# A change to a kernel

A Trainium2 kernel in Tile. Each change is traced through the code before it is run; then its result is given, and at the end why.

## The inputs

From the reference program:

~~~python
D_MODEL = 1024
BATCH = 1
SEQ = 512
DEPTH = 1
ATTN_HEADS = D_MODEL // 256
ATTN_HEAD_DIM = 64
ATTN_V_DIM = 2 * ATTN_HEAD_DIM
ATTN_QK_WIDTH = ATTN_HEADS * 2 * ATTN_HEAD_DIM
ATTN_V_WIDTH = ATTN_HEADS * ATTN_V_DIM
Q_BLOCK = 128
NEG_INF = -1e30
REL_BUCKETS = 32
REL_MAX_DISTANCE = 128
SSM_GROUP_CH = 16
SSM_WIDTH = D_MODEL // 2
SSM_GROUPS = SSM_WIDTH // SSM_GROUP_CH
SSM_STATE = 64
SSM_DT_MIN = 1e-3
SSM_DT_MAX = 1e-1
SSM_EIG_MAX_RE = -1e-4
N_BRANCHES = 2
SPLIT_Q = ATTN_QK_WIDTH
SPLIT_K = SPLIT_Q + ATTN_QK_WIDTH
SPLIT_V = SPLIT_K + ATTN_V_WIDTH
SPLIT_U = SPLIT_V + SSM_WIDTH
IN_WIDTH = SPLIT_U + N_BRANCHES * D_MODEL
MOE_GROUPS = 4
MOE_EXPERTS_PER_GROUP = 8
MOE_EXPERTS = MOE_GROUPS * MOE_EXPERTS_PER_GROUP
MOE_TOP_K = 2
MOE_D_FF = D_MODEL // 2
MOE_BLOCK = 256
NORM_EPS = 1e-6
SUBLN_EPS = 1e-5
kernel_name = 'hybrid_diffattn_s5_hiermoe_block'
~~~

The reference program's inputs, by name, type and shape:

~~~text
x: float32 [1, 512, 1024]
c: float32 [1, 1024]
w_ada: float32 [1, 1024, 6144]
b_ada: float32 [1, 6144]
norm1_g: float32 [1, 1024]
w_in: float32 [1, 1024, 4096]
rel_bias: float32 [32, 4]
lambda_q1: float32 [1, 64]
lambda_k1: float32 [1, 64]
lambda_q2: float32 [1, 64]
lambda_k2: float32 [1, 64]
subln_g: float32 [1, 128]
ssm_lambda_re: float32 [1, 32, 64]
ssm_lambda_im: float32 [1, 32, 64]
ssm_log_step: float32 [1, 32]
ssm_b_re: float32 [1, 32, 64, 16]
ssm_b_im: float32 [1, 32, 64, 16]
ssm_c_re: float32 [1, 32, 16, 64]
ssm_c_im: float32 [1, 32, 16, 64]
ssm_d: float32 [1, 32, 16]
w_glu: float32 [1, 512, 1024]
w_proj_attn: float32 [1, 512, 1024]
w_proj_ssm: float32 [1, 512, 1024]
w_out: float32 [1, 1024, 1024]
norm2_g: float32 [1, 1024]
w_router_group: float32 [1, 1024, 4]
b_router_group: float32 [1, 4]
w_router_expert: float32 [1, 4, 1024, 8]
b_router_expert: float32 [1, 4, 8]
w_expert_in: float32 [1, 32, 1024, 1024]
w_expert_out: float32 [1, 32, 512, 1024]
final_g: float32 [1024]
~~~

## The kernel

This version passes the check below. Parts that the changes do not touch are left out, as marked.

~~~python
import math
from contextlib import ExitStack
import concourse.bass as bass
import concourse.tile as tile
from concourse import mybir
from concourse._compat import with_exitstack
F32 = mybir.dt.float32
F32R = mybir.dt.float32r
BF16 = mybir.dt.bfloat16
I32 = mybir.dt.int32
AF = mybir.ActivationFunctionType
OP = mybir.AluOpType
AX = mybir.AxisListType
PSUM = bass.MemoryType.PSUM
DRAM = bass.MemoryType.DRAM
T, D = 512, 1024
KC = D // 128
NT = T // 128
NE = 32
CAP = 64
H = 4
NST = 16
MAGIC = 12582912.0
TWO_PI = 2.0 * math.pi
# ... lines 25 to 28 left out
LAMBDA_INIT = 0.8 - 0.6 * math.exp(-0.3 * 0)
SUBLN_EPS = 1e-5
LN2_HI = 0.693359375
LN2_LO = math.log(2.0) - LN2_HI
NWS = 4
NWH = 4
RING = 17
FA, FB = 3, 3
GIVE = [(), (), (0, ), (1, ), (2, 3), (4, ), (5, ), (6, 7)]
COL = {"c": 0, "bada": 8, "g1": 24, "subg": 32, "lre": 33, "lim": 49, "ls": 65, "dsk": 81, "ident": 85, "sel": 213}
NCOL = 217
CST = {"iota": 0, "ustr": 512, "tri": 640, "tri4": 704, "i64": 720, "tok": 784}
NCST = 792
def _ap(t, off, pat):
    a = t[:] if not isinstance(t, bass.AP) else t
    return bass.AP(tensor=a.tensor, offset=a.offset + off, ap=pat)
@with_exitstack
def hybrid_block(ctx: ExitStack, tc: tile.TileContext, x, cols, cst, ada_a, ada_b, b_rows, bc_rows, lamv, relb,
                 onehot, units, rw, rb, bpad, cpad, w_ein, w_eout, out, dbg=None):
    nc = tc.nc
    V, S, G, TE = nc.vector, nc.scalar, nc.gpsimd, nc.tensor
    dbg = dbg or {}
    def dump(name, t):
        if name in dbg:
            nc.sync.dma_start(dbg[name], t)
    per = ctx.enter_context(tc.tile_pool(name="per", bufs=1))
    psum = ctx.enter_context(tc.tile_pool(name="psum", bufs=1, space=PSUM))
    dram = ctx.enter_context(tc.tile_pool(name="dram", bufs=1, space=DRAM))
    def bank(i, shape=(128, 512), name=None):
        return psum.tile(list(shape), F32, tag=f"b{i}", name=name or f"bank{i}")
    p1 = ExitStack()
    late = p1.enter_context(tc.tile_pool(name="late", bufs=1))
    early = p1.enter_context(tc.tile_pool(name="early", bufs=1))
    mid = p1.enter_context(tc.tile_pool(name="mid", bufs=1))
    def t1(tag, shape, dt=F32, name=None):
        pool = late if tag[:-1] == "tmp" else mid if tag[:-1] in ("BT", "CT", "sgA", "xs") else early
        return pool.tile(list(shape), dt, tag=tag, name=name or tag)
    def tt(o, a, b, op, eng=None):
        return (eng or V).tensor_tensor(o, a, b, op=op)
    def ts(o, a, s1, op0, s2=None, op1=None, eng=None):
        (eng or V).tensor_scalar(o, a, s1, s2, op0=op0, **({"op1": op1} if op1 is not None else {}))
    def stt(o, a, s, b, op0, op1, **k):
        V.scalar_tensor_tensor(o, a, s, b, op0=op0, op1=op1, **k)
    def f32(a):
        return a.bitcast(F32)
    colt = per.tile([128, NCOL], F32, name="colt")
    nc.sync.dma_start(colt, cols)
    xs = [per.tile([128, D], F32, name=f"X{i}", tag=f"X{i}") for i in range(NT)]
    for i in range(NT):
        nc.sync.dma_start(xs[i], x[i * 128:(i + 1) * 128, :])
    cstt = per.tile([128, NCST], F32, name="cstt")
    ident = colt[:, COL["ident"]:COL["ident"] + 128]
    iota = cstt[:, 0:512]
    i64 = cstt[:, CST["i64"]:CST["i64"] + 64]
    def col(name, n=1, off=0):
        return colt[:, COL[name] + off:COL[name] + off + n]
    def const(name, v, dt=F32, shape=(128, 1)):
        t = per.tile(list(shape), dt, name=name)
        V.memset(t, v)
        return t
    eps6 = const("eps6", 1e-6)
    halfpi = const("halfpi", math.pi / 2)
    NU = 52
    wu, wst, gate1 = {}, {}, []
    def load(u):
        if u not in wst:
            wst[u] = late.tile([128, 1024], F32, tag="WS", bufs=NWS, name=f"ws{u}")
            nc.sync.dma_start(wst[u], units[u])
    def unit(u):
# ... lines 98 to 104 left out
        hi = mid.tile([128, 1024], F32R, tag="WH", bufs=NWH, name=f"wh{u}")
        lo = mid.tile([128, 1024], F32R, tag="WL", bufs=NWH, name=f"wl{u}")
# ... lines 107 to 110 left out
    def ahead(u):
        for v in range(u, min(u + 2, NU)):
            unit(v)
    def blk(b, n=1):
        if b % 8 == 0:
            ahead(b // 8)
        hi, lo = unit(b // 8)[(b % 8) // 4]
        o = 128 * (b % 4)
        return hi[:, o:o + 128 * n], lo[:, o:o + 128 * n]
    def mm3(o, w, xx, start, stop, w_first=True):
        wh, wl = w
        xh, xl = xx
        prs = ((wh, xh), (wh, xl), (wl, xh))
        for i, (a, b) in enumerate(prs):
            if not w_first:
                a, b = b, a
            TE.matmul(o, a, b, start=start and i == 0, stop=stop and i == 2)
    def mm3x(o, st, mv, start, stop):
        (sh, sl), (mh, ml) = st, mv
        for i, (a, b) in enumerate(((sh, mh), (sh, ml), (sl, mh))):
            TE.matmul(o, a, b, start=start and i == 0, stop=stop and i == 2)
    cact = early.tile([128, KC], F32, name="cact")
    S.activation(cact, col("c", 8), AF.Silu)
    c32 = early.tile([128, KC, 32], F32, name="c32")
    V.tensor_copy(c32, cact[:, :, None].to_broadcast([128, KC, 32]))
    def sl(t, i):
        return t[:, i]
    def pair(shape=(128, 2, 512), name="pair"):
        return psum.tile(list(shape), F32, tag="b23", name=name)
    def two(i, name):
        if i == 0:
            return [bank(0, name=name), bank(1, name=name)]
        t = pair(name=name)
        return [t[:, 0], t[:, 1]]
    prm = early.tile([128, 32, NST], F32, name="prm")
    names = ("lr", "st", "mag", "ang", "k", "r", "ar", "sn", "cs", "are", "aim", "fh", "fl", "f2h", "f2l", "den", "nr",
             "cor", "coi", "t0", "t1", "mag2", "a2r", "a2i", "er", "ei", "nei")
    P_ = {n: prm[:, i] for i, n in enumerate(names)}
    lre, lim, lst = col("lre", NST), col("lim", NST), col("ls", NST)
    ki = early.tile([128, NST], I32, name="ki")
    def exp_(o, v, k, r):
        ts(r, v, -87.0, OP.max, 88.0, OP.min)
        ts(k, r, 1.0 / math.log(2.0), OP.mult, MAGIC, OP.add)
        ts(k, k, -MAGIC, OP.add)
        stt(r, k, -LN2_HI, r, OP.mult, OP.add)
        stt(r, k, -LN2_LO, r, OP.mult, OP.add)
        ts(o, r, 1.0 / 5040, OP.mult)
        for f in (720, 120, 24, 6, 2, 1):
            stt(o, o, 1.0 / f, r, OP.add, OP.mult)
        ts(ki, k, 127.0, OP.add)
        ts(ki, ki, 23, OP.logical_shift_left)
        stt(o, o, 1.0, ki.bitcast(F32), OP.add, OP.mult)
    def params_a():
        p = P_
        ts(p["lr"], lre, -1e-4, OP.min)
        exp_(p["st"], lst, p["k"], p["t1"])
        tt(p["t0"], p["lr"], p["st"], OP.mult)
        exp_(p["mag"], p["t0"], p["k"], p["t1"])
        tt(p["ang"], lim, p["st"], OP.mult)
# ... lines 170 to 172 left out
        for _ in range(2):
# ... lines 174 to 212 left out
    def w32(a):
        return a[:, :, None].to_broadcast([128, NST, 32])
    def v32(a):
        return a.rearrange("p (t h) -> p t h", h=32)
    def rsqrt(o, v, tmp):
        ts(o.bitcast(I32), v.bitcast(I32), -0.5, OP.mult, 1597463007.0, OP.add)
        for _ in range(3):
            stt(tmp, o, -0.5, v, OP.mult, OP.mult)
            tt(tmp, tmp, o, OP.mult)
            stt(o, tmp, 1.5, o, OP.add, OP.mult)
    st4 = per.tile([128, 4, NT], F32, name="st4")
# ... lines 224 to 226 left out
        S.activation(scr, xs[i], AF.Square, accum_out=st4[:, 0, i:i + 1])
# ... lines 228 to 234 left out
    tx = [late.tile([128, 512], F32, tag="mag", bufs=2, name="tx") for i in range(2)]
    BT = [t1(f"BT{i}", [128, 2, 4, 128], name=f"BT{i}") for i in range(2)]
    CT = [t1(f"CT{i}", [128, 2, NST, 32], name=f"CT{i}") for i in range(2)]
    G0 = early.tile([128, 4, 32], F32, name="G0")
    def cmul(o_re, o_im, a_re, a_im, b_re, b_im, tmp):
        tt(o_re, a_re, b_re, OP.mult)
        tt(tmp, a_im, b_im, OP.mult)
        tt(o_re, o_re, tmp, OP.subtract)
        tt(o_im, a_re, b_im, OP.mult)
        tt(tmp, a_im, b_re, OP.mult)
        tt(o_im, o_im, tmp, OP.add)
    def load_bc():
        nc.sync.dma_start(bp, bpad)
        nc.sync.dma_start(CT[0].rearrange("p r t h -> p r (t h)"), cpad)
    def setup_b():
        cmul(v32(bb[0]), v32(bb[1]), w32(P_["cor"]), w32(P_["coi"]), v32(bp[:, 0]), v32(bp[:, 1]), v32(tx[0]))
        cmul(v32(abb[0]), v32(abb[1]), w32(P_["are"]), w32(P_["aim"]), v32(bb[0]), v32(bb[1]), v32(tx[0]))
    def setup_t():
        for i, e in enumerate((bb, abb)):
            for ri in range(2):
                ps = bank(6, name="bt")
                for c in range(4):
                    TE.transpose(ps[:, c * 128:(c + 1) * 128], e[ri][:, c * 128:(c + 1) * 128], ident)
                S.copy(BT[i][:, ri].rearrange("p c s -> p (c s)"), ps)
# ... lines 259 to 263 left out
        ps = bank(6, (128, 4, 32), name="g0")
# ... lines 265 to 272 left out
    def bT(a, c):
        return a[:, 4 * c:4 * c + 4][:, :, None].to_broadcast([128, 4, 128])
# ... lines 275 to 287 left out
        S.activation(sinT[c], ph, AF.Sin, scale=6.283185)
        stt(kk, ph, -1.0, ph, OP.mult, OP.max)
        S.activation(cosT[c], kk, AF.Sin, bias=halfpi, scale=-TWO_PI)
# ... lines 291 to 293 left out
    hh, hl = (per.tile([128, KC, T], F32R, tag=a, name=a) for a in ("hh", "hl"))
    def hT(k):
        return hh[:, k], hl[:, k]
    ADA_TAGS = [["sgA0", "sgA1", "xs0", "xs1"], [("k0", "k1"), ("k2", "k3"), ("v0", "v1"), ("v2", "v3")],
# ... lines 298 to 323 left out
    gsc = early.tile([128, 4, 2, 2], F32, name="gsc")
    def mod_quarter(cc):
# ... lines 326 to 332 left out
        row = early.tile([128, 128], F32, tag="mrow", name="mrow")
# ... lines 334 to 341 left out
    def xpose_x(k):
        xTp[k] = bank(7, name="xT")
        for i in range(NT):
            TE.transpose(xTp[k][:, i * 128:(i + 1) * 128], xs[i][:, k * 128:(k + 1) * 128], ident)
    def make_h(k):
        g = gsc[:, k // 2, 0, k % 2:k % 2 + 1]
        s_ = gsc[:, k // 2, 1, k % 2:k % 2 + 1]
        hf = late.tile([128, T], F32, tag="hf", bufs=2, name="hf")
        S.activation(hT(k)[0], xTp[k], AF.Identity, scale=g, bias=s_)
        S.activation(hf, xTp[k], AF.Identity, scale=g, bias=s_)
        tt(hT(k)[1], hf, f32(hT(k)[0]), OP.subtract)
    acc = two(0, "acc0") + two(1, "acc2") + [bank(m, name=f"acc{m}") for m in (4, 5)]
    def group0(k):
        for m in range(6):
            mm3(acc[m], blk(6 * k + m), hT(k), k == 0, k == KC - 1)
# ... lines 357 to 379 left out
    def q_evac(h, ps):
        qT[h] = t1(f"q{h}", [128, T])
        S.activation(qT[h], ps, AF.Copy, scale=0.125)
# ... lines 383 to 387 left out
    def abank(name="acc"):
        flip[0] ^= 1
        return bank(flip[0], name=name)
    def in_chunk(b0):
        ps = abank()
        for k in range(KC):
            mm3(ps, blk(b0 + k), hT(k), k == 0, k == KC - 1)
            tick()
        return ps
    def do_qk(m):
        ps = in_chunk(48 + 8 * m)
        if m < 2:
            q_evac(2 + m, ps)
        else:
            kT[m - 2] = t1(f"k{m - 2}", [128, T], name=f"kT{m - 2}")
            S.copy(kT[m - 2], ps)
    def do_v():
        ps = [bank(b, name="vps") for b in (0, 1, 5, 6)]
        for k in range(KC):
            xh, xl = hT(k)
            vw = blk(96 + 4 * k, 4)
            for i in range(NT):
                tk = slice(i * 128, (i + 1) * 128)
                mm3x(ps[i], (xh[:, tk], xl[:, tk]), vw, k == 0, k == KC - 1)
                tick()
        for i in range(NT):
            vt[i] = t1(f"v{i}", [128, T], name=f"vt{i}")
            S.copy(vt[i], ps[i])
    SGS = ["BT0", "BT1", "CT0", "CT1"]
    SGA = ["sgA0", "sgA1", "xs0", "xs1"]
    thA, thS = [None] * 4, [None] * 4
    def gate_steps(br, m):
        lst_, tg = ((thA, SGA[m // 2]), (thS, SGS[m // 2]))[br]
        ps = abank()
        for k in range(KC):
            mm3(ps, blk(128 + 64 * br + 8 * m + k), hT(k), k == 0, k == KC - 1)
            yield
        if m % 2 == 0:
            lst_[m // 2] = t1(tg, [128, 2, T], name=f"th{br}{m}")
        S.activation(lst_[m // 2][:, m % 2], ps, AF.Tanh, scale=0.5)
    ygh, ygl = [None] * 4, [None] * 4
    def sh4(a, jj):
        return a[:, 2 * jj:2 * jj + 2, None].to_broadcast([128, 2, 2, 128])
# ... lines 431 to 442 left out
        cs, sn = sh4(cosT[c], jj), sh4(sinT[c], jj)
# ... lines 444 to 450 left out
    def ssm_mag(c):
        mg = late.tile([128, 4, 128], F32, tag="mag", bufs=2, name="mag")
        V.tensor_copy(mg, bT(P_["mag2"], c))
        V.memset(mg[:, :, 0:1], 0.0)
        return mg
    def ssm_scan(c, zz, mg, a):
# ... lines 457 to 460 left out
        if a:
            it = early.tile([128, 4, 4], F32, tag="inj", bufs=2, name="inj")
# ... lines 463 to 469 left out
    def ssm_back(c, zz, x_, jj):
        m12 = t1("tmp0", [128, 2, 2, 2, 128], name="m12")
        m34 = t1("tmp1", [128, 2, 2, 2, 128], name="m34")
        cs, sn = sh4(cosT[c], jj), sh4(sinT[c], jj)
        r4, i4 = (z[:, :, 2 * jj:2 * jj + 2].rearrange("p a j b -> p j a b") for z in zz)
        tt(m12[:, 0], r4, cs, OP.mult)
        tt(m12[:, 1], i4, sn, OP.mult)
        tt(m34[:, 0], i4, cs, OP.mult)
        tt(m34[:, 1], r4, sn, OP.mult)
        for o, m, op in ((x_[0], m12, OP.subtract), (x_[1], m34, OP.add)):
            tt(o[:, 2 * jj:2 * jj + 2, 1:257].rearrange("p j (a b) -> p j a b", a=2), m[:, 0], m[:, 1], op)
    def ssm_states():
        x_ = [t1(f"xs{i}", [128, 4, 257], name="xri"[0:1] + "ri"[i]) for i in range(2)]
        for t in x_:
            V.memset(t[:, :, 0:1], 0.0)
        return x_
    def ssm_y(c, x_):
# ... lines 487 to 499 left out
        f = late.tile([128, T], F32, tag="hf", bufs=2, name="yf")
# ... lines 501 to 508 left out
    def ztiles(c):
        o = 2 * (c % 2)
        return [per.tile([128, 2, 4, 128], F32, tag=f"X{o + i}", name=f"z{i}") for i in range(2)]
# ... lines 512 to 547 left out
    mrd = dram.tile([4, D], F32, name="mrd")
    mvb = {}
    AD_TAGS = ["sgA0", "sgA1", "AD0"]
    def ada_unit(i):
# ... lines 552 to 556 left out
        for j in range(4):
            TE.matmul(mvb[r][32 * j:32 * j + 32], c32[:, k], st[:, 256 * j:256 * j + 256], start=k == 0, stop=k == KC - 1,
                      skip_group_check=True)
        if k == 7:
            mr = early.tile([128, 256], F32, tag="mr", name="mr")
            nc.sync.dma_start(mr, _ap(b_rows, r * D, [[256, 4], [0, 32], [1, 256]]))
            tt(mr, mvb[r], mr, OP.add)
            nc.sync.dma_start(mrd[r:r + 1].rearrange("o (j n) -> (o j) n", j=4), mr[0:128:32])
    oht = late.tile([33, 640], F32, tag="WS", bufs=NWS, name="oht")
    rbt = early.tile([33, H], F32, name="rbt")
    nc.sync.dma_start(oht, onehot)
    nc.sync.dma_start(rbt, relb)
    lamt = early.tile([128, 4, 64], F32, name="lamt")
    nc.sync.dma_start(lamt, _ap(lamv, 0, [[0, 128], [64, 4], [1, 64]]))
    tv = late.tile([4, 640], F32, tag="WS", bufs=NWS, name="tv")
    for j in range(2):
        ps = bank(5 + j, (4, 320), "tvp")
        TE.matmul(ps, rbt, oht[:, 320 * j:320 * j + 320], start=True, stop=True)
        S.copy(tv[:, 320 * j:320 * j + 320], ps)
    tvd = dram.tile([4, 640], F32, name="tvd")
    nc.sync.dma_start(tvd, tv)
    bsd = dram.tile([H, 128, T], F32, name="bsd")
    nc.sync.dma_start(bsd, _ap(tvd, 127, [[640, H], [-1, 128], [1, T]]))
    Bt = {}
    def bias_load(h):
        Bt[h] = t1(f"sin{h}", [128, T], name=f"B{h}")
        nc.sync.dma_start(Bt[h], bsd[h])
    lmt = per.tile([128, 8], F32, name="lmt")
# ... lines 585 to 587 left out
    S.activation(lmt[:, 2:4], lmt[:, 0:2], AF.Exp)
    stt(lmt[:, 4:5], lmt[:, 2:3], LAMBDA_INIT, lmt[:, 3:4], OP.add, OP.subtract)
    nlam = lmt[:, 5:6]
    ts(nlam, lmt[:, 4:5], -1.0, OP.mult)
    g08 = lmt[:, 6:7]
    ts(g08, col("subg"), 1.0 - LAMBDA_INIT, OP.mult)
    NSTEP, NSSM, NADA = 112, 30, 84
    steps = ssm_steps()
    done = [0]
    def tick():
        n = done[0]
        done[0] += 1
        if n >= NSTEP:
            return
        if (n + 1) * NSSM // NSTEP > n * NSSM // NSTEP:
            next(steps, None)
        if n < NADA and (n + 1) * 32 // NADA > n * 32 // NADA:
            ada_unit(n * 32 // NADA)
    for m in range(6):
# ... lines 607 to 609 left out
        for _ in gate_steps(0, m):
# ... lines 611 to 613 left out
    def attn_scores(h, qb):
        if qb == 0:
            r0s[h] = early.tile([128, 5 * NT], F32, tag="r0", bufs=2, name="r0")
        n = 128 * (qb + 1)
        pp = pps[h, qb] = per.tile([128, 2, T], F32, tag=f"X{qb}", name="pp")
        sm = early.tile([128, 8], F32, tag="sm", bufs=4, name="sm")
        ps = two(1, "sc")
        for m in range(2):
            r = slice(64 * m, 64 * m + 64)
            TE.matmul(ps[m][:, :n], qT[h][r, 128 * qb:128 * qb + 128], kT[h][r, :n], start=True, stop=True)
        for m in range(2):
            V.tensor_tensor_reduce(pp[:, m, :n], ps[m][:, :n], Bt[h][:, T - n:], 1.0, -3e38, OP.add, OP.max, sm[:, m:m + 1])
        ts(sm[:, 2:4], sm[:, 0:2], -1.0, OP.mult)
        for m in range(2):
            S.activation(pp[:, m, :n], pp[:, m, :n], AF.Exp, bias=sm[:, 2 + m:3 + m], accum_out=sm[:, 4 + m:5 + m])
        V.reciprocal(sm[:, 6:8], sm[:, 4:6])
        stt(sm[:, 7:8], sm[:, 4:5], sm[:, 7:8], nlam, OP.mult, OP.mult)
        stt(pp[:, 0, :n], pp[:, 1, :n], sm[:, 7:8], pp[:, 0, :n], OP.mult, OP.add)
        sms[h, qb] = sm
    def attn_turn(h, qb):
        tp = bank(7, (128, 4, 128), "wtp")
        for kb in range(qb + 1):
            TE.transpose(tp[:, kb], pps[h, qb][:, 0, 128 * kb:128 * kb + 128], ident)
        wTs[h, qb] = t1(f"tmp{qb % 2}", [128, NT, 128], name="wT")
        S.copy(wTs[h, qb][:, :qb + 1], tp[:, :qb + 1])
    def attn_values(h, qb):
        if qb == 0:
            pvs[h] = bank(4 + h % 2, (128, NT, 128), "pv")
            ofs[h] = late.tile([128, NT, 128], F32, tag="mag", bufs=2, name="of")
        r0 = r0s[h]
        for kb in range(qb + 1):
            TE.matmul(pvs[h][:, qb], wTs[h, qb][:, kb], vt[kb][:, 128 * h:128 * h + 128], start=kb == 0, stop=kb == qb)
        S.activation(ofs[h][:, qb], pvs[h][:, qb], AF.Copy, scale=sms[h, qb][:, 6:7])
        V.tensor_tensor_reduce(scr2, ofs[h][:, qb], ofs[h][:, qb], 1.0, 0.0, OP.mult, OP.add, r0[:, 4 + qb:5 + qb])
    def attn_norm(h):
        r0 = r0s[h]
        ts(r0[:, 4:8], r0[:, 4:8], 1.0 / 128, OP.mult, SUBLN_EPS, OP.add)
        rsqrt(r0[:, 8:12], r0[:, 4:8], r0[:, 12:16])
        for qb in range(NT):
            ts(ofs[h][:, qb], ofs[h][:, qb], r0[:, 8 + qb:9 + qb], OP.mult)
    def attn_out(h):
        tp = bank(6, (128, NT, 128), "otp")
        for qb in range(NT):
            TE.transpose(tp[:, qb], ofs[h][:, qb], ident)
        f = late.tile([128, T], F32, tag="hf", bufs=2, name="of")
        yah[h] = t1(f"q{h}", [128, T], F32R, name=f"yah{h}")
        yal[h] = t1(f"k{h}", [128, T], F32R, name=f"yal{h}")
        tpf = tp.rearrange("p a b -> p (a b)")
        S.activation(yah[h], tpf, AF.Copy, scale=g08)
        ts(f, tpf, g08, OP.mult)
        dump(f"o{h}", f)
        tt(yal[h], f, f32(yah[h]), OP.subtract)
    ysh, ysl = [None] * 4, [None] * 4
    def fill_steps():
# ... lines 668 to 670 left out
        for i in range(4):
            pl, pg = two(i % 2, "plg")
            for o, ps in ((0, pg), (4, pl)):
# ... lines 674 to 676 left out
                if ps is pg:
                    th = late.tile([128, T], F32, tag="mag", bufs=2, name="thg")
                    S.activation(th, pg, AF.Tanh, scale=0.5)
            f = late.tile([128, T], F32, tag="hf", bufs=2, name="ysf")
            stt(f, th, 1.0, pl, OP.add, OP.mult)
            dump(f"ysf{i}", f)
            ysh[i] = t1(f"v{i}", [128, T], F32R, name=f"ysh{i}")
            ysl[i] = t1(f"sin{i}", [128, T], F32R, name=f"ysl{i}")
            S.copy(ysh[i], f)
            tt(ysl[i], f, f32(ysh[i]), OP.subtract)
    fills = fill_steps()
    def fill(n):
        for _ in range(n):
            next(fills, None)
    scr2 = early.tile([128, 128], F32, name="scr2")
    seq = [(h, qb) for h in range(H) for qb in range(NT)]
    NA = len(seq)
    with tc.manual_schedule(engines={mybir.EngineType.PE}):
        for t in range(NA + 3):
# ... lines 696 to 705 left out
            if 1 <= t < NA + 1:
                attn_turn(*seq[t - 1])
            if t >= 4 and t % 4 == 2:
                attn_out(t // 4 - 1)
            fill(FB)
        for _ in fills:
            pass
    xs = [per.tile([128, D], F32, name=f"x1_{i}", tag=f"X{i}") for i in range(NT)]
    for i in range(NT):
        nc.sync.dma_start(xs[i], x[i * 128:(i + 1) * 128, :])
    gate1.append(t1("tmp0", [128, D], name="gate1"))
    g2s = t1("tmp1", [128, D], name="g2s")
    sh2 = [late.tile([128, T], F32, tag="mag", bufs=2, name=f"sh2{i}") for i in range(2)]
    gate2 = per.tile([128, D], F32, name="gate2")
    g2row = late.tile([128, D], F32, tag="WS", bufs=NWS, name="g2row")
    nc.sync.dma_start(g2row, _ap(bc_rows, 0, [[0, 128], [1, D]]))
    nc.sync.dma_start(gate1[0], _ap(mrd, 0, [[0, 128], [1, D]]))
    for q in range(2):
        nc.sync.dma_start(sh2[q], _ap(mrd, D + T * q, [[0, 128], [1, T]]))
    nc.sync.dma_start(g2s, _ap(mrd, 2 * D, [[0, 128], [1, D]]))
    nc.sync.dma_start(gate2, _ap(mrd, 3 * D, [[0, 128], [1, D]]))
    stt(g2s, g2s, 1.0, g2row, OP.add, OP.mult)
    mh, ml = (per.tile([128, NT, D], F32R, tag=a, name=b) for a, b in (("hh", "mh"), ("hl", "ml")))
    for i in range(4):
        m2s = []
        for m in (2 * i, 2 * i + 1):
# ... lines 732 to 742 left out
            dump(f"m2_{m}", m2)
            m2s.append(m2)
        for j in range(2):
            cs = slice(256 * i + 128 * j, 256 * i + 128 * j + 128)
            v = m2s[j].rearrange("p (i t) -> p i t", t=128)
            S.activation(mh[:, :, cs], v, AF.Copy, scale=0.5)
            stt(ml[:, :, cs], v, 0.5, f32(mh[:, :, cs]), OP.mult, OP.subtract)
    rwt = late.tile([128, KC, 36], F32, name="rwt")
    nc.sync.dma_start(rwt, rw)
    crow = late.tile([128, 36], F32, name="crow")
    nc.sync.dma_start(crow, _ap(rb, 0, [[0, 128], [1, 36]]))
    ubf = late.tile([128, 128], BF16, name="ubf")
    V.tensor_copy(ubf, cstt[:, CST["ustr"]:CST["ustr"] + 128])
    obf = per.tile([128, 128], BF16, name="obf")
    V.memset(obf, 1.0)
    Msum = [per.tile([128, NE], BF16, name=f"Ms{i}") for i in range(NT)]
    Rm = per.tile([128, NT, NE], F32, name="Rm")
    Cw = per.tile([128, NT, NE], F32, name="Cw")
    cwt = per.tile([128, NT, NE // 2, 6], F32R, name="cwt")
    nx = per.tile([128, NT, 8], F32, name="nx")
    La = per.tile([128, NT, 36], F32, name="La")
    rk32 = per.tile([128, NT, 4, 8], F32, name="rk32")
    oga = per.tile([128, NT, 4], F32, name="oga")
    zz = per.tile([128, 8, NT], F32, name="zz")
    e4 = per.tile([128, NT, 4], F32, name="e4")
    o1, o2 = (per.tile([128, NT, 32], F32, name=a) for a in ("o1", "o2"))
    Ma = per.tile([128, NT, 4, 8], BF16, name="Ma")
# ... lines 770 to 772 left out
    h2h, h2l, xg_ = ([None] * NT for _ in range(3))
    def n_(i, j):
        return nx[:, i, j:j + 1]
    def inv_norm(i, s_):
        v, y, t = n_(i, 4), n_(i, 5), n_(i, 6)
        S.activation(t, s_, AF.Sqrt, bias=eps6, scale=1.0 / D)
        ts(v, s_, 1.0 / D, OP.mult, 1e-6, OP.add)
        V.reciprocal(y, t)
        stt(t, y, -0.5, v, OP.mult, OP.mult)
        tt(t, t, y, OP.mult)
        stt(n_(i, 7), t, 1.5, y, OP.add, OP.mult)
        return n_(i, 7)
    def rank_of(rk, v, n, g, tri):
        sh_ = [128, g, n, n]
        gt = late.tile(sh_, BF16, tag=f"gt{n}", name="gt")
        eq = late.tile(sh_, BF16, tag=f"eq{n}", name="eq")
        vj, vi = v[:, :, None, :].to_broadcast(sh_), v[:, :, :, None].to_broadcast(sh_)
        tt(gt, vj, vi, OP.is_gt)
        tt(eq, vj, vi, OP.is_equal)
        tt(eq, eq, tri[:, None].to_broadcast(sh_), OP.mult)
        tt(gt, gt, eq, OP.add)
        V.tensor_reduce(rk, gt, axis=AX.X, op=OP.add)
    def x1_part(i, c0, n, ps):
        cs = slice(c0, c0 + n)
        tt(xs[i][:, cs], xs[i][:, cs], ps, OP.add)
        if c0 == 0:
            xg_[i] = late.tile([128, D], F32, tag="WS", bufs=NWS, name="xg")
        tt(xg_[i][:, cs], xs[i][:, cs], g2s[:, cs], OP.mult, eng=V if c0 else G)
        S.activation(ps, xs[i][:, cs], AF.Square, accum_out=n_(i, 1 if c0 else 0))
        if c0:
            tt(n_(i, 0), n_(i, 0), n_(i, 1), OP.add)
        if c0 + n == D:
            dump(f"x1_{i}", xs[i])
            inv_norm(i, n_(i, 0))
    def mtile(k, i):
        ks = slice(128 * k, 128 * k + 128)
        return mh[:, i, ks], ml[:, i, ks]
    turned, nturn, last = {}, [0], [None]
    def turn(src_, key):
        nturn[0] ^= 1
        tp = bank(7, (128, 4, 128), "h2tp") if nturn[0] else pair((128, 8, 128), "h2tp")
        n = src_.shape[1] // 128
        for k in range(n):
            TE.transpose(tp[:, k], src_[:, 128 * k:128 * k + 128], ident)
        turned[key] = late.tile([128, 4, 128], F32, tag="hf", bufs=2, name="h2T")
        S.copy(turned[key][:, :n], tp[:, :n])
    def logits(lp, key, c0, n):
        for k in range(n // 128):
            TE.matmul(lp, turned[key][:, k], rwt[:, c0 // 128 + k], start=k == 0, stop=k == n // 128 - 1,
                      skip_group_check=True)
    P0 = per.tile([128, NT, 2, CAP], F32R, name="P0")
    lp4 = bank(6, (128, NT + 1, 72), "lp4")
    lps = [lp4[:, i, :36] for i in range(NT + 1)]
    def stage_t(i, c0=0, n=T):
        turn(xg_[i][:, c0:c0 + n], (i, c0))
    def stage_l(i, c0=0, n=T):
        logits(lps[i], (i, c0), c0, n)
        L = La[:, i]
# ... lines 831 to 834 left out
        if c0 + n < D:
            return
        stt(L, L, n_(i, 7), crow, OP.mult, OP.add)
        dump(f"lg{i}", L)
        rank_of(rk32[:, i], L[:, 4:36].rearrange("p (g e) -> p g e", e=8), 8, 4, tri8)
        rk4 = late.tile([128, 1, 4], F32, tag="rk4", name="rk4")
        rank_of(rk4, L[:, None, 0:4], 4, 1, tri4)
        ts(oga[:, i], rk4[:, 0], 0.0, OP.is_equal)
        stt(Ma[:, i], rk32[:, i], 2.0, oga[:, i][:, :, None].to_broadcast([128, 4, 8]), OP.is_lt, OP.mult)
    def stage_h(i):
        h2f = xg_[i]
        h2h[i], h2l[i] = mh[:, i], ml[:, i]
        for q in range(2):
            cs = slice(512 * q, 512 * q + 512)
            stt(h2f[:, cs], h2f[:, cs], n_(i, 7), sh2[q], OP.mult, OP.add)
        for q in range(2):
            cs = slice(512 * q, 512 * q + 512)
            S.copy(h2h[i][:, cs], h2f[:, cs])
            tt(h2l[i][:, cs], h2f[:, cs], f32(h2h[i][:, cs]), OP.subtract, eng=G)
    def stage_r(i):
        M = Ma[:, i].rearrange("p g e -> p (g e)")
        rp = lp4[:, i, 36:68]
        TE.matmul(rp, ubf, M, start=True, stop=i == 0, skip_group_check=True)
        if i:
            TE.matmul(rp, obf, Msum[i - 1], start=False, stop=True, skip_group_check=True)
        stt(Rm[:, i], M, -1000.0, rp, OP.mult, OP.add)
        last[0] = tt(P0[:, i], i64[:, None, :].to_broadcast([128, 2, CAP]), Rm[:, i, 0:2, None].to_broadcast([128, 2, CAP]),
           OP.is_equal)
        if i:
            tt(Msum[i], Msum[i - 1], M, OP.add)
        else:
            V.tensor_copy(Msum[i], M)
    def xg_mm(xg, P, i):
        l = P[:, i].rearrange("p a b -> p (a b)")
        for q in range(2):
            for w, hx in enumerate((h2h, h2l)):
                TE.matmul(xg[q], l, hx[i][:, 512 * q:512 * q + 512], start=i == 0 and w == 0, stop=i == NT - 1 and w == 1)
    def weights():
        lg = La[:, :, 0:4]
        def z3(j, n):
            return zz[:, j][:, :, None].to_broadcast([128, NT, n])
        V.tensor_reduce(zz[:, 0], lg, axis=AX.X, op=OP.max)
        tt(e4, lg, z3(0, 4), OP.subtract)
        S.activation(e4, e4, AF.Exp)
        V.tensor_reduce(zz[:, 1], e4, axis=AX.X, op=OP.add)
        ogb = oga[:, :, :, None].to_broadcast([128, NT, 4, 8])
        stt(o1.rearrange("p t (g e) -> p t g e", e=8), rk32, 0.0, ogb, OP.is_equal, OP.mult)
        tt(o2, Ma2, o1, OP.subtract)
        for j, o in ((0, o1), (1, o2)):
            tt(Cw, La[:, :, 4:36], o, OP.mult)
            V.tensor_reduce(zz[:, 2 + j], Cw, axis=AX.X, op=OP.add)
        tt(zz[:, 4], zz[:, 3], zz[:, 2], OP.subtract)
        S.activation(zz[:, 4], zz[:, 4], AF.Exp)
        stt(zz[:, 5], zz[:, 4], 1.0, zz[:, 1], OP.add, OP.mult)
        V.reciprocal(zz[:, 6], zz[:, 5])
        tt(zz[:, 7], zz[:, 6], zz[:, 4], OP.mult)
        tt(o1, o1, z3(6, 32), OP.mult)
# ... lines 892 to 895 left out
        V.tensor_copy(hi, c4)
        tt(cwt[:, :, :, 1:4:2], c4, f32(hi), OP.subtract)
        V.tensor_copy(cwt[:, :, :, 4:6], cstt[:, CST["tok"]:CST["tok"] + 2 * NT].rearrange("p (t b) -> p t b", b=2)[
            :, :, None, :].to_broadcast([128, NT, NE // 2, 2]))
        cnt = bank(6, (128, NE), "cnt")
        TE.matmul(cnt, obf, Msum[NT - 1], start=True, stop=True)
        V.tensor_reduce(cf, cnt, axis=AX.X, op=OP.max)
        V.tensor_copy(ci, cf)
    cf = per.tile([128, 1], F32, name="cf")
    ci = per.tile([128, 1], I32, name="ci")
# ... lines 906 to 909 left out
    def stage_x(i):
        xg_mm(xg0, P0, i)
    t_, l_, r_, h_, x_ = stage_t, stage_l, stage_r, stage_h, stage_x
    beside = {(0, 4): [(t_, 0)], (0, 6): [(t_, 1)],
              (1, 0): [(l_, 0)], (1, 1): [(t_, 2)], (1, 2): [(l_, 1), (t_, 0, T)], (1, 4): [(t_, 3)],
              (1, 5): [(l_, 2), (l_, 0, T), (h_, 0)], (1, 7): [(l_, 3)],
              (2, 2): [(t_, 1, T)], (2, 4): [(r_, 0)], (2, 5): [(l_, 1, T), (h_, 1)],
              (3, 2): [(x_, 0)], (3, 4): [(t_, 2, T)], (3, 6): [(r_, 1)], (3, 8): [(l_, 2, T), (h_, 2)],
              (3, 12): [(t_, 3, T, 256)],
              (3, 15): [(x_, 1), (l_, 3, T, 256), (t_, 3, 768, 256), (r_, 2), (l_, 3, 768, 256), (h_, 3), (x_, 2), (r_, 3),
                        (x_, 3)]}
    with tc.manual_schedule(engines={mybir.EngineType.PE}):
# ... lines 922 to 931 left out
        for i in range(NT):
            ps = bank((5, 0, 1, 0)[i], name="po2")
            n = T if i < 3 else 256
            for s_ in range(KC * T // n):
                k, c0 = s_ % KC, n * (s_ // KC)
                if c0 and k == 0:
                    ps = bank(1, name="po2")
                mm3x(ps[:, c0:c0 + n], mtile(k, i), [w[:, c0:c0 + n] for w in unit(48 + k // 2)[k % 2]], k == 0, k == KC - 1)
                if k == KC - 1:
                    x1_part(i, T + c0, n, ps[:, c0:c0 + n])
                for f, *a in beside.get((i, s_), ()):
                    f(*a)
            if i == 0:
                xg0 = [bank(4 + q, name="xg") for q in range(2)]
    dump("Rm", Rm)
    p1.close()
    p2 = ctx.enter_context(tc.tile_pool(name="p2", bufs=1, reuse_waits="tile"))
    p2r = ctx.enter_context(tc.tile_pool(name="p2r", bufs=1, reuse_waits="tile"))
    NP = NE // 2
    ring = {}
    nring = [1]
    def slot(name):
        nring[0] += 1
        return p2r.tile([128, 2, D], F32, tag=f"r{nring[0] % RING}", name=name)
    def fetch(p):
        if p >= NP or p in ring:
            return
        r = []
        for q in range(6):
            for e in range(2):
                t = slot(f"w{p}_{q}_{e}")
                src_ = w_ein[2 * p + e, 256 * q:256 * q + 256] if q < 4 else w_eout[2 * p + e, 256 * (q - 4):256 * (q - 3)]
                nc.sync.dma_start(t, src_.rearrange("(k p) f -> p k f", p=128))
                r.append(t)
        ring[p] = r
    disp = {}
    def xpose(dst, src_, n, b):
        for q in range(0, n, 4):
            tp = bank(b + (q // 4) % 2, (128, 4, 128), "xtp")
            for k in range(4):
                TE.transpose(tp[:, k], src_[:, 128 * (q + k):128 * (q + k) + 128], ident)
            (S.copy if q else V.tensor_copy)(dst[:, q:q + 4], tp)
    def chosen(p):
        if p == 0:
            return P0
        P = p2.tile([128, NT, 2, CAP], F32R, tag="P", name="P")
        tt(P, i64[:, None, None, :].to_broadcast([128, NT, 2, CAP]),
           Rm[:, :, 2 * p:2 * p + 2, None].to_broadcast([128, NT, 2, CAP]), OP.is_equal)
        return P
    def rows_out(xg):
        xsb = p2.tile([128, D], F32, tag="xsb", name="xsb")
        for q in range(2):
            (S.copy if q else V.tensor_copy)(xsb[:, 512 * q:512 * q + 512], xg[q])
        return xsb
    def rows_turn(xsb):
        xT = p2.tile([128, KC, 128], F32, tag="xT", name="xT")
        xpose(xT, xsb, KC, 6)
        return xT
    def places(p, P):
        ix = bank(6, (128, 6), "ix")
        for i in range(NT):
            TE.matmul(ix, P[:, i].rearrange("p a b -> p (a b)"), cwt[:, i, p], start=i == 0, stop=i == NT - 1)
        ws = p2.tile([128, 8], F32, tag="ws", bufs=3, name="ws")
        V.tensor_copy(ws[:, 0:6], ix)
        for e in range(2):
            r = slice(64 * e, 64 * e + 64)
            tt(ws[r, 6:7], ws[r, 2 * e:2 * e + 1], ws[r, 2 * e + 1:2 * e + 2], OP.add)
        ts(ws[:, 7:8], ws[:, 4:5], -1.0, OP.add)
        PT = p2.tile([128, T], F32R, tag="PT", bufs=2, name="PT")
        ts(PT, iota, ws[:, 7:8], OP.is_equal)
        disp[p] = (None, ws, PT)
    def act(hid):
        a = p2.tile([128, 512], F32, tag="yf", name="sa")
        S.activation(a, hid[0], AF.Silu)
        tt(a, a, hid[1], OP.mult)
        return a
    def act_turn(a):
        hT_ = p2.tile([128, 4, 128], F32, tag="hT", name="hT")
        xpose(hT_, a, 4, 7)
        return hT_
    def weigh(p, yb):
        ys = []
        for q in range(2):
            if p < NP - 1:
                yf, yh, yl = (p2.tile([128, 512], t, tag=a, name=a) for a, t in (("yf", F32), ("yh", F32R), ("yl", F32R)))
            else:
                yf = p2r.tile([128, 2, D], F32, tag=f"r{q}", name="yf")[:, 0, :512]
                yh, yl = (p2r.tile([128, 2, D], F32R, tag=f"r{2 + 2 * j + q}", name="y")[:, 0, :512] for j in range(2))
            stt(yf, yb[q], disp[p][1][:, 6:7], gate2[:, 512 * q:512 * q + 512], OP.mult, OP.mult)
            S.copy(yh, yf)
            tt(yl, yf, f32(yh), OP.subtract)
            ys.append((yh, yl))
        return ys
    def give(p, ys, i, q, b):
        cs = slice(512 * q, 512 * q + 512)
        ps = bank(b, name="cb")
        for w in range(2):
            TE.matmul(ps, disp[p][2][:, 128 * i:128 * i + 128], ys[q][w], start=w == 0, stop=w == 1)
        tt(xs[i][:, cs], xs[i][:, cs], ps, OP.add)
    def overflow():
        cov = p2.tile([128, NT, NE], F32, tag="P", name="cov")
        ts(cov, Rm, CAP - 1000.0, OP.is_ge)
        tt(cov, cov, Cw, OP.mult)
        covd = dram.tile([NE, 128, NT], F32, name="covd")
        for i in range(NT):
            nc.sync.dma_start(covd[:, :, i].rearrange("e p -> p e"), cov[:, i])
        with tc.For_i(0, NE) as e:
            cv = p2.tile([128, NT], F32, tag="cv", name="cv")
            nc.sync.dma_start(cv, covd[bass.ds(e, 1)].rearrange("e p t -> p (e t)"))
            for i in range(NT):
                xsb = p2.tile([128, D], F32, tag="xsb", name="oxs")
                tt(xsb, f32(h2h[i]), f32(h2l[i]), OP.add)
                xT = p2.tile([128, KC, 128], F32, tag="xT", name="oxT")
                xpose(xT, xsb, KC, 6)
                hid = [bank(q, name="ohid") for q in range(2)]
                for kq in range(4):
                    w = slot("ow")
                    nc.sync.dma_start(w, w_ein[bass.ds(e, 1), 256 * kq:256 * kq + 256].rearrange("e (k p) f -> p (e k) f", p=128))
                    for kk in range(2):
                        k = 2 * kq + kk
                        for q in range(2):
                            TE.matmul(hid[q], xT[:, k], w[:, kk, 512 * q:512 * q + 512], start=k == 0, stop=k == KC - 1)
                hT_ = act_turn(act(hid))
                yb = [bank(4 + q, name="oyb") for q in range(2)]
                for fq in range(2):
                    w = slot("ow")
                    nc.sync.dma_start(w, w_eout[bass.ds(e, 1), 256 * fq:256 * fq + 256].rearrange("e (k p) f -> p (e k) f", p=128))
                    for kk in range(2):
                        f = 2 * fq + kk
                        for q in range(2):
                            TE.matmul(yb[q], hT_[:, f], w[:, kk, 512 * q:512 * q + 512], start=f == 0, stop=f == 3)
                for q in range(2):
                    cs = slice(512 * q, 512 * q + 512)
                    yf = p2.tile([128, 512], F32, tag="yf", name="oyf")
                    stt(yf, yb[q], cv[:, i:i + 1], gate2[:, cs], OP.mult, OP.mult)
                    tt(xs[i][:, cs], xs[i][:, cs], yf, OP.add)
    for i in range(2):
        p2r.tile([128, 2, D], F32, tag=f"r{i}", name="low")
    ctx.enter_context(tc.manual_schedule(engines={mybir.EngineType.SP, mybir.EngineType.PE}))
    fetch(0)
    fetch(1)
    xT = rows_turn(rows_out(xg0))
    P = P0
    ys = pend = None
    for p in range(NP):
        fetch(p)
        fetch(p + 1)
        if p:
            ys = weigh(p - 1, yb)
        hid = [bank(q, name="hid") for q in range(2)]
        for k in range(KC):
            for q in range(2):
                for e in range(2):
                    TE.matmul(hid[q][64 * e:64 * e + 64], xT[:, k, 64 * e:64 * e + 64],
                              ring[p][2 * (k // 2) + e][:, k % 2, 512 * q:512 * q + 512], start=k == 0, stop=k == KC - 1,
                              skip_group_check=True)
            if p:
                for n in GIVE[k]:
                    give(p - 1, ys, n % 4, n // 4, 4 + n % 2)
        a = act(hid)
        if p == 0:
            with tc.issue_after(last[0].ins):
                weights()
            places(0, P0)
        if p + 1 < NP:
            P = chosen(p + 1)
            xg = [bank(4 + q, name="xg") for q in range(2)]
            for i in range(NT):
                if i == 2:
                    hT_ = act_turn(a)
                xg_mm(xg, P, i)
            places(p + 1, P)
            xsb = rows_out(xg)
        else:
            hT_ = act_turn(a)
        yb = two(1, "yb")
        for f in range(4):
            for q in range(2):
                for e in range(2):
                    TE.matmul(yb[q][64 * e:64 * e + 64], hT_[:, f, 64 * e:64 * e + 64],
                              ring[p][8 + 2 * (f // 2) + e][:, f % 2, 512 * q:512 * q + 512], start=f == 0, stop=f == 3,
                              skip_group_check=True)
            if f == 0 and p + 1 < NP:
                xT = rows_turn(xsb)
    ov = nc.values_load(ci[0:1, 0:1], min_val=0, max_val=2 * T)
    with tc.If(ov > CAP):
        overflow()
    fg = slot("fg")[:, 0]
    nc.sync.dma_start(fg, _ap(bc_rows, D, [[0, 128], [1, D]]))
    def finish(i):
        fo = slot("fo")
        S.activation(fo[:, 1], xs[i], AF.Square, accum_out=n_(i, 2))
        r_ = inv_norm(i, n_(i, 2))
        stt(fo[:, 0], xs[i], r_, fg, OP.mult, OP.mult)
        nc.sync.dma_start(out[128 * i:128 * i + 128, :], fo[:, 0])
    ys = weigh(NP - 1, yb)
    for i in range(NT):
        for q in range(2):
            give(NP - 1, ys, i, q, (0, 1, 4, 5, 6, 7)[(2 * i + q) % 6])
        finish(i)
_INS = []
def _layout(inputs):
    import numpy as np
    g = {k: np.asarray(v) for k, v in inputs.items()}
    f = np.float32
    L = {}
    L["x"] = g["x"][0]
    wa = g["w_ada"][0].reshape(KC, 128, 6, 4, 256)
    ba = g["b_ada"][0].reshape(6, D)
    def colv(v):
        return v.reshape(-1, 128).T
    def states(v):
        return v.reshape(NST, 2, 64).transpose(1, 2, 0).reshape(128, NST)
    sel = np.zeros((128, 4), f)
    for j in range(4):
        sel[32 * j, j] = 1
    L["cols"] = np.concatenate([
        colv(g["c"][0]), colv(ba[1]), colv(ba[0]), colv(g["norm1_g"][0]), g["subln_g"][0][:, None],
# ... lines 1150 to 1155 left out
    L["cst"] = np.concatenate([
        np.tile(iot, (128, 1)), np.triu(np.ones((128, 128), f), 1),
        np.tile(np.tril(np.ones((8, 8), f), -1).reshape(1, 64), (128, 1)),
        np.tile(np.tril(np.ones((4, 4), f), -1).reshape(1, 16), (128, 1)), np.tile(iot[:64] - 1000, (128, 1)), tok], 1)
# ... lines 1160 to 1162 left out
    L["b_rows"] = ba[2:]
    L["bc_rows"] = np.stack([g["norm2_g"][0], g["final_g"]])
    L["lamv"] = np.stack([g["lambda_q1"][0], g["lambda_k1"][0], g["lambda_q2"][0], g["lambda_k2"][0]])
    L["relb"] = np.concatenate([g["rel_bias"], np.ones((1, H), f)], 0)
# ... lines 1167 to 1178 left out
    def kblocks(m):
        return [m[:, :, 128 * j:128 * j + 128].transpose(0, 1, 2) for j in range(m.shape[2] // 128)]
    blocks = []
    g0 = np.concatenate([u, q[:, :, :256]], 2)
    for kc in range(KC):
        for m in range(6):
            blocks.append(g0[kc, :, 128 * m:128 * m + 128])
    def bym(mat):
        for m in range(mat.shape[2] // 128):
            for kc in range(mat.shape[0]):
                blocks.append(mat[kc, :, 128 * m:128 * m + 128])
    bym(q[:, :, 256:])
    bym(k)
    for kc in range(KC):
        for j in range(4):
            blocks.append(v[kc, :, 128 * j:128 * j + 128])
    bym(ga)
    wg = g["w_glu"][0].reshape(4, 128, 1024)
    for m in range(4):
        for off in (512, 0):
            for kc in range(4):
                blocks.append(wg[kc, :, off + 128 * m:off + 128 * m + 128])
    pa = g["w_proj_attn"][0].reshape(4, 128, 1024)
    pss = g["w_proj_ssm"][0].reshape(4, 128, 1024)
    for m in range(8):
        for mat in (pa, pss):
            for kc in range(4):
                blocks.append(mat[kc, :, 128 * m:128 * m + 128])
    wo = g["w_out"][0].reshape(KC, 128, 1024)
    for half in range(2):
        for kc in range(KC):
            for j in range(4):
                blocks.append(wo[kc, :, 512 * half + 128 * j:512 * half + 128 * j + 128])
    L["units"] = np.stack(blocks).reshape(52, 8, 128, 128).transpose(0, 2, 1, 3).reshape(52, 128, 1024)
    r = np.concatenate([g["w_router_group"][0], g["w_router_expert"][0].transpose(1, 0, 2).reshape(D, NE)], 1)
# ... lines 1214 to 1216 left out
    cp = np.zeros((2, 2, 64, NST, 2, 16), f)
    for n_, (bm, cm) in enumerate((("ssm_b_re", "ssm_c_re"), ("ssm_b_im", "ssm_c_im"))):
        bb = g[bm][0].reshape(NST, 2, 64, 16)
        cc = g[cm][0].reshape(NST, 2, 16, 64)
        for j in range(2):
            bp[n_, j, :, :, j] = bb[:, j].transpose(1, 0, 2)
            cp[n_, j, :, :, j] = cc[:, j].transpose(2, 0, 1)
    L["bpad"] = bp.reshape(2, 128, 512).transpose(1, 0, 2)
    L["cpad"] = cp.reshape(2, 128, 512).transpose(1, 0, 2)
    L["w_ein"] = g["w_expert_in"][0]
    L["w_eout"] = g["w_expert_out"][0]
    return {k: np.ascontiguousarray(v) for k, v in L.items()}
def kernel(**inputs):
    import numpy as np
    import concourse.bacc as bacc
    from concourse.bass_utils import run_bass_kernel_spmd
    arrays = _layout(inputs)
    nc = bacc.Bacc("TRN2", target_bir_lowering=False, num_devices=1, dynamic_dma_scratch_size=1024)
    args = [nc.dram_tensor(k, a.shape, mybir.dt.from_np(a.dtype), kind="ExternalInput").ap() for k, a in arrays.items()]
    o = nc.dram_tensor("out", (T, D), F32, kind="ExternalOutput").ap()
    with tile.TileContext(nc, schedule_with_timeline_sim=True) as tc:
        hybrid_block(tc, *args, o)
    r = run_bass_kernel_spmd(nc, [arrays], core_ids=[0])
    return r.results[0]["out"].reshape(1, T, D)
~~~

## The check

Each version is built for the chip and then run in the instruction-level simulator with its race detector on. The run must end, and the outputs must be finite and agree with the reference within bounds. A version can fail by a data race, a semaphore race, a deadlock, NaN or inf, wrong values, a read of memory that it has not written, or a refusal by the build. The simulator fills memory that was never written with NaN and refuses most reads of bytes that still belong to an earlier tile. Tile gives a tile its slot at its first write; tiles of one tag take their slots in the order in which the code first writes them, while other ready work may be reordered; a deadlock over slots is found when the kernel is built.

## Change 1, to the kernel above

~~~diff
--- before.py
+++ after.py
@@ -960,7 +960,11 @@
         for q in range(6):
             for e in range(2):
                 t = slot(f"w{p}_{q}_{e}")
-                src_ = w_ein[2 * p + e, 256 * q:256 * q + 256] if q < 4 else w_eout[2 * p + e, 256 * (q - 4):256 * (q - 3)]
+                if q >= 4 and p == NP - 1:
+                    t = t.rearrange("p k (j c) -> p (k j) c", c=T)
+                    src_ = w_eout[2 * p + e, :, T * (q - 4):T * (q - 3)]
+                else:
+                    src_ = w_ein[2 * p + e, 256 * q:256 * q + 256] if q < 4 else w_eout[2 * p + e, 256 * (q - 4):256 * (q - 3)]
                 nc.sync.dma_start(t, src_.rearrange("(k p) f -> p k f", p=128))
                 r.append(t)
         ring[p] = r
@@ -1009,19 +1013,16 @@
         hT_ = p2.tile([128, 4, 128], F32, tag="hT", name="hT")
         xpose(hT_, a, 4, 7)
         return hT_
-    def weigh(p, yb):
-        ys = []
-        for q in range(2):
-            if p < NP - 1:
-                yf, yh, yl = (p2.tile([128, 512], t, tag=a, name=a) for a, t in (("yf", F32), ("yh", F32R), ("yl", F32R)))
-            else:
-                yf = p2r.tile([128, 2, D], F32, tag=f"r{q}", name="yf")[:, 0, :512]
-                yh, yl = (p2r.tile([128, 2, D], F32R, tag=f"r{2 + 2 * j + q}", name="y")[:, 0, :512] for j in range(2))
-            stt(yf, yb[q], disp[p][1][:, 6:7], gate2[:, 512 * q:512 * q + 512], OP.mult, OP.mult)
-            S.copy(yh, yf)
-            tt(yl, yf, f32(yh), OP.subtract)
-            ys.append((yh, yl))
-        return ys
+    def weigh(p, yb, q):
+        if p < NP - 1:
+            yf, yh, yl = (p2.tile([128, 512], t, tag=a, name=a) for a, t in (("yf", F32), ("yh", F32R), ("yl", F32R)))
+        else:
+            yf = p2r.tile([128, 2, D], F32, tag=f"r{q}", name="yf")[:, 0, :512]
+            yh, yl = (p2r.tile([128, 2, D], F32R, tag=f"r{2 + 2 * j + q}", name="y")[:, 0, :512] for j in range(2))
+        stt(yf, yb[q], disp[p][1][:, 6:7], gate2[:, 512 * q:512 * q + 512], OP.mult, OP.mult)
+        S.copy(yh, yf)
+        tt(yl, yf, f32(yh), OP.subtract)
+        return yh, yl
     def give(p, ys, i, q, b):
         cs = slice(512 * q, 512 * q + 512)
         ps = bank(b, name="cb")
@@ -1070,6 +1071,8 @@
     ctx.enter_context(tc.manual_schedule(engines={mybir.EngineType.SP, mybir.EngineType.PE}))
     fetch(0)
     fetch(1)
+    fgr = p2.tile([8, 128], F32, name="fgr")
+    nc.sync.dma_start(fgr, bc_rows[1:2].rearrange("o (j c) -> (o j) c", c=128))
     xT = rows_turn(rows_out(xg0))
     P = P0
     ys = pend = None
@@ -1077,7 +1080,7 @@
         fetch(p)
         fetch(p + 1)
         if p:
-            ys = weigh(p - 1, yb)
+            ys = [weigh(p - 1, yb, q) for q in range(2)]
         hid = [bank(q, name="hid") for q in range(2)]
         for k in range(KC):
             for q in range(2):
@@ -1105,30 +1108,53 @@
         else:
             hT_ = act_turn(a)
         yb = two(1, "yb")
+        if p == NP - 1:
+            break
         for f in range(4):
             for q in range(2):
                 for e in range(2):
                     TE.matmul(yb[q][64 * e:64 * e + 64], hT_[:, f, 64 * e:64 * e + 64],
                               ring[p][8 + 2 * (f // 2) + e][:, f % 2, 512 * q:512 * q + 512], start=f == 0, stop=f == 3,
                               skip_group_check=True)
-            if f == 0 and p + 1 < NP:
+            if f == 0:
                 xT = rows_turn(xsb)
     ov = nc.values_load(ci[0:1, 0:1], min_val=0, max_val=2 * T)
     with tc.If(ov > CAP):
         overflow()
-    fg = slot("fg")[:, 0]
-    nc.sync.dma_start(fg, _ap(bc_rows, D, [[0, 128], [1, D]]))
-    def finish(i):
-        fo = slot("fo")
-        S.activation(fo[:, 1], xs[i], AF.Square, accum_out=n_(i, 2))
-        r_ = inv_norm(i, n_(i, 2))
-        stt(fo[:, 0], xs[i], r_, fg, OP.mult, OP.mult)
-        nc.sync.dma_start(out[128 * i:128 * i + 128, :], fo[:, 0])
-    ys = weigh(NP - 1, yb)
-    for i in range(NT):
-        for q in range(2):
-            give(NP - 1, ys, i, q, (0, 1, 4, 5, 6, 7)[(2 * i + q) % 6])
-        finish(i)
+    fg = p2.tile([128, D], F32, tag="xsb", name="fg")
+    for q in range(2):
+        ps = bank(6 + q, name="fgp")
+        for j in range(4):
+            TE.matmul(ps[:, 128 * j:128 * j + 128], ident[0:8, 4 * q + j:4 * q + j + 1].to_broadcast([8, 128]), fgr,
+                      start=True, stop=True, skip_group_check=True)
+        S.copy(fg[:, 512 * q:512 * q + 512], ps)
+    S.activation(st4[:, 0, 0:1], eps6, AF.Sqrt)
+    fo = [slot("fo") for _ in range(NT)]
+    ys = []
+    for q in range(2):
+        cs = slice(512 * q, 512 * q + 512)
+        for f in range(4):
+            for e in range(2):
+                TE.matmul(yb[q][64 * e:64 * e + 64], hT_[:, f, 64 * e:64 * e + 64], ring[NP - 1][8 + 2 * q + e][:, f],
+                          start=f == 0, stop=f == 3, skip_group_check=True)
+        ys.append(weigh(NP - 1, yb, q))
+        for i in range(NT):
+            give(NP - 1, ys, i, q, (0, 1, 4, 5)[i])
+            S.activation(fo[i][:, 1, cs], xs[i][:, cs], AF.Square, accum_out=n_(i, q))
+            if q == 0:
+                ts(n_(i, 2), n_(i, 0), 1.0 / D, OP.mult, 1e-6, OP.add)
+                tt(fo[i][:, 0, cs], xs[i][:, cs], fg[:, cs], OP.mult, eng=G)
+            else:
+                v, y, t, r_ = (n_(i, j) for j in (3, 4, 5, 6))
+                stt(v, n_(i, 1), 1.0 / D, n_(i, 2), OP.mult, OP.add)
+                S.activation(t, v, AF.Sqrt)
+                V.reciprocal(y, t)
+                stt(t, y, -0.5, v, OP.mult, OP.mult)
+                tt(t, t, y, OP.mult)
+                stt(r_, t, 1.5, y, OP.add, OP.mult)
+                S.activation(fo[i][:, 0, :512], fo[i][:, 0, :512], AF.Copy, scale=r_)
+                stt(fo[i][:, 0, cs], xs[i][:, cs], r_, fg[:, cs], OP.mult, OP.mult)
+                nc.sync.dma_start(out[128 * i:128 * i + 128, :], fo[i][:, 0])
 _INS = []
 def _layout(inputs):
     import numpy as np
~~~

### Trace

1. The hunks, in order.
 - `fetch`: for `p == NP - 1` and `q >= 4`, the four w_eout tiles are viewed as [128, 4, 512] and filled with column halves instead of row halves.
 - `weigh`: split into one call per q. Tags are unchanged: yf/yh/yl, or r{q}, r{2+q}, r{4+q} for the last pair.
 - New p2 tile `fgr` [8,128] and its DMA, on SP after `fetch(1)`.
 - Loop: `ys` is now a list of two `weigh` calls. At p = 15 a `break` comes before the yb matmuls.
 - Tail, after `tc.If(ov > CAP): overflow()`: `fg` moves from a ring slot to tag `xsb`, built by matmuls into banks 6 and 7. Four `fo` slots are named at once. The last yb matmuls run per q, then weigh, give, norm and store.

2. Shapes of the last `fetch`. A slot is [128, 2, 1024]. `"p k (j c) -> p (k j) c"` with c=512 gives [128, 4, 512], where (k, j) strides merge as 1024 = 2*512. The source `w_eout[2p+e, :, 512*(q-4):...]` is [512, 512], giving [128, 4, 512]. Index f in the tail picks row chunk f, and 8+2q+e picks half q and expert e. In `r`, entry 8+2(q'-4)+e is fetch q', so the halves agree. This closes.

3. `fgr`: row j holds columns 128j to 128j+127. The stationary `ident[0:8, m:m+1].to_broadcast([8,128])` with m = 4q+j is 1 only on row m, so the product is fgr row m on all 128 partitions. K=8, output 512 columns per bank over four pieces, each with start=True on disjoint columns. Clearing the bits leaves earlier pieces' data, as the Trainium skill's PSUM page states, and nothing accumulates. `fgr` is written by its DMA before any read. This closes.

4. Ring numbers. `nring` starts at 1 and is incremented before use, so pair p takes counts 2+12p to 13+12p. Pair 15 takes 182 to 193: 182 mod 17 = 12, so w_ein lies in r12 to r16, r0, r1, r2 and w_eout in r3, r4, r5, r6. Pair 0 was r2 to r13; pair 7 takes 86 to 97, r1 to r12.

5. Does `weigh(15, yb, 0)` overwrite weights still needed? It writes r0, r2 and r4. r4 is entry 9 (q=0, e=1), read by the four q=0 matmuls just before. Entries 10 and 11 are r5 and r6, still live and untouched. `weigh(15, yb, 1)` writes r1, r3, r5: r3 is entry 8, already used, and r5 is entry 10, read by the q=1 matmuls before it. This closes by the order of the loop body.

6. The `fo` slots: does naming all four early hurt? The overflow code, traced once by Python, calls `slot("ow")` 4*(4+2) = 24 times, counts 194 to 217. So `fo` takes 218 to 221: r14, r15, r16, r0. r0 is also `yf` of weigh(15, yb, 0), but `yf` is first written before `fo[3]`, and its last readers are in `weigh`. The slot passes from one to the other in first-write order. This closes.

7. What has moved across the `If`? Before the change, all 16 matmuls of p = 15 stood in the loop, ahead of `ov = nc.values_load`. Now `break` skips them, and they stand after `overflow()`. Their inputs, `hT_` and `ring[15][8..11]`, are written before the `If` and read after it. So the question is whether `overflow` writes the same tags.

8. `hT`: at p = 15 the `else` branch runs `hT_ = act_turn(a)`, which takes `p2.tile(..., tag="hT")`, in a pool with bufs=1. Within `overflow`, `hT_ = act_turn(act(hid))` takes a new tile of tag `hT`. The Python name there is local, so the outer `hT_` still names the p = 15 tile. The single slot belongs to that tile until its last reader, the tail's `TE.matmul(yb[q]..., hT_[:, f, ...], ...)`, which comes after the `If`.

9. Its write in `overflow` therefore waits for a release that needs the tail matmuls. Can those go first? PE is under `tc.manual_schedule(engines={SP, PE})`, which keeps code order, and the overflow's transposes and matmuls on PE stand in front of them. An `If` is also scheduled as one unit, with nothing from outside interleaved. So the overflow block waits on the tail matmuls, and the tail matmuls stand behind the overflow block. This is a cycle over one slot.

10. Does the false condition at run time help? `overflow()` is traced in either case, and slots are given for the traced instructions while building. With `ov <= CAP` the instructions would be skipped on the chip, but the slot still has to be found at build.

11. The same cycle in the ring: the overflow's i=2 trip takes counts 206 to 211, r2 to r7. Its writes to r3, r4, r5 and r6 are SP DMAs into slots whose pair-15 w_eout tiles are read only by the tail matmuls. SP is also in manual order. A second, independent cycle on four tags agrees with the first.

12. Other tags across the `If`: `xsb` of p = 14 has its last reader in `rows_turn`, before it; `fg` is written after it. `yb` is tag b23, which `overflow` does not use (banks 0, 1, 4, 5, 6, 7). `disp[15]`'s `ws` and `PT` are not retaken there. `a` (tag yf) was read by the p = 15 transposes. These close.

13. Tail operands: GpSimd's `tt(fo[i][:, 0, cs], xs, fg)` touches SBUF only. For q=0, n_(i,0) and n_(i,2) are written before they are read, and for q=1 n_(i,1) and n_(i,3..6) follow in order. The output is halves scaled by r_ times fg. The values would be right.

14. Weighing up: arithmetic, shapes and ring use within the tail hold. The move of the last down-projection past the overflow block makes `hT` and r3 to r6 live across code that retakes them. That holds on every schedule and does not depend on the data. The forecast is a deadlock over slots, found while the kernel is built. Were the slots handed over instead, the tail would read another tile's data, a less likely form.

Verdict before the run: it deadlocks (chance of passing: 4 in 100).

### Result

The version deadlocked.

~~~text
DeadlockException: Deadlock detected!
Tile hT_6816 (needed by I-6749, BassTileConditionalBlock from kernel.py::1122) is waiting for a slot of tag 'hT' (without tag= or offset=, a tile's tag is its name) of pool 'p2' (bufs=1); all of that tag's slots are held by hT_6727.
If the tiles on a line above must be live at the same time, raise bufs= for their tag or give some of them another tag.
  line 1263, in kernel: with tile.TileContext(nc, schedule_with_timeline_sim=True) as tc:
~~~

## Trying a fix

Steps 7 to 9 found this fault: hT_6816 is the overflow's tile, I-6749 its conditional block, and hT_6727 pair 15's tile, held for matmuls after the `If`. Step 11's cycle over r3 to r6 is mended too. The repair must spare both tile sets while keeping the split tail.

~~~diff
--- before.py
+++ after.py
@@ -1010,6 +1010,6 @@
         tt(a, a, hid[1], OP.mult)
         return a
-    def act_turn(a):
-        hT_ = p2.tile([128, 4, 128], F32, tag="hT", name="hT")
+    def act_turn(a, tag="hT"):
+        hT_ = p2.tile([128, 4, 128], F32, tag=tag, name="hT")
         xpose(hT_, a, 4, 7)
         return hT_
@@ -1047,5 +1047,5 @@
                 hid = [bank(q, name="ohid") for q in range(2)]
                 for kq in range(4):
-                    w = slot("ow")
+                    w = p2r.tile([128, 2, D], F32, tag=f"r{7 + (6 * i + kq) % 10}", name="ow")
                     nc.sync.dma_start(w, w_ein[bass.ds(e, 1), 256 * kq:256 * kq + 256].rearrange("e (k p) f -> p (e k) f", p=128))
                     for kk in range(2):
@@ -1056,5 +1056,5 @@
                 yb = [bank(4 + q, name="oyb") for q in range(2)]
                 for fq in range(2):
-                    w = slot("ow")
+                    w = p2r.tile([128, 2, D], F32, tag=f"r{7 + (6 * i + 4 + fq) % 10}", name="ow")
                     nc.sync.dma_start(w, w_eout[bass.ds(e, 1), 256 * fq:256 * fq + 256].rearrange("e (k p) f -> p (e k) f", p=128))
                     for kk in range(2):
@@ -1107,5 +1107,5 @@
             xsb = rows_out(xg)
         else:
-            hT_ = act_turn(a)
+            hT_ = act_turn(a, "yh")
         yb = two(1, "yb")
         if p == NP - 1:
~~~

Pair 15's `hT_` takes tag `yh`, also 2 KiB per partition, free after pair 14's gives and unused by `overflow`. The overflow cycles r7 to r16 and spares r3 to r6. Its slots no longer advance `nring`, so `fo` gets counts 194 to 197, r7 to r10, apart from `weigh`'s r0 to r5. No space is added. The remaining risk is the untested tail: the broadcast stationary operand, `fgr`, or another hidden tie across the `If`. Passing is likely. Chance of passing: 83 in 100.

The patched version passed the check.

The pass confirms that the patch's two parts, the `yh` tag and the ring tags, together clear the build and give right values in the simulator; it was not run on a chip. Neither the `yh` edit nor the ring edits were tested alone, and the result does not show whether the overflow branch was taken. The patch cures the fault for the check and keeps the split tail. It gives up ring depth: the overflow's weights rotate over ten slots instead of seventeen.

## Why change 1 failed

A tag with one slot cannot be retaken inside a block when engine order keeps its holder's last reader behind that block. The rule follows from the allocator, which hands a slot on only after all uses, and from PE and SP being kept in code order around a block that is scheduled as one unit. Before the change the 16 down-projection matmuls of p = 15 stood in the loop, ahead of the `If`, so neither `hT_` nor the w_eout slots were live across it.

On a chip. The build stops while the instructions are being ordered, so no program exists and nothing reaches a chip.

The trace in hindsight. Steps 7 to 9 hold and decided it: the move across the `If`, the one slot, and PE order closing the cycle. The failing build also bears out step 10: the slot is needed at build time whatever `ov` is.

Step 11's second cycle recounts correctly, but no run showed it alone. The patched version removes it together with the first, since its overflow keeps to r7 to r16. The ring numbers in steps 4 to 6 also recount for the version that failed.

To carry over. When a consumer is moved past a conditional block and engine order keeps it there, list every tile it keeps live across the block. Check that the block's body, which is built even if never run, never needs the slot that such a tile holds: it must not take that tile's tag if the tag has one slot, and must find enough other slots for its own tiles of that tag if it has more. This includes tags chosen by a modulo counter.
